# A change to a kernel

A Trainium2 kernel in raw Bass. Each change is traced through the code before it is run; then its result is given, and at the end why.

## The inputs

From the reference program:

~~~python
D_MODEL = 2048
BATCH = 1
SEQ = 256
DEPTH = 1
CHUNK = 64
H_A = 8
DK_A = 128
DV_A = 128
D_A = H_A * DK_A
H_B = 8
DH_B = 128
D_B = H_B * DH_B
N_PAST_CHUNKS = 8
BAND = N_PAST_CHUNKS + 1
REL_FUTURE = CHUNK - 1
REL_PAST = 2 * CHUNK - 1
N_REL = REL_FUTURE + REL_PAST + 1
D_FF = -(-8 * D_MODEL // (3 * 256)) * 256
N_IN = 4 * D_A + 3 * D_B + 2 * D_MODEL
EPS = 1e-6
HEAD_DIM = 128
MIX_WIDTH = D_MODEL
NSA_HEADS = MIX_WIDTH // 2 // HEAD_DIM
NSA_KV_GROUPS = 2
NSA_HPG = NSA_HEADS // NSA_KV_GROUPS
MOBA_HEADS = MIX_WIDTH // 2 // HEAD_DIM
CMP_LEN = 32
CMP_STRIDE = 16
CMP_HIDDEN = HEAD_DIM
SEL_LEN = 64
SEL_TOPK = 16
WINDOW = 512
MOBA_BLOCK = 256
MOBA_TOPK = 3
D_FF_2 = 4 * D_MODEL
ROPE_THETA = 10000.0
NSA_Q_CHUNK = 64
MOBA_Q_CHUNK = 16
NSA_Q_W = NSA_HEADS * HEAD_DIM
NSA_KV_W = NSA_KV_GROUPS * HEAD_DIM
NSA_GATE_W = 3 * NSA_HEADS
MOBA_W = MOBA_HEADS * HEAD_DIM
IN_WIDTHS = (NSA_Q_W,) + (NSA_KV_W,) * 6 + (NSA_GATE_W, MOBA_W, MOBA_W, MOBA_W)
def setup_inputs(seed=0):
    out = dict(first_inputs(seed))
    for name, value in second_inputs(seed + 1).items():
        if name != "x":
            out[name + "_2"] = value
    return out
def setup_inputs(seed=0):
    import zlib
    import numpy as np
    out = dict(_drawn_inputs(seed))
    spreads = {}
    factors = {'b_gate': 8.0,
     'norm_mix': 5.456,
     'norm_ffn': 15.317,
     'hgrn_lb_logits': 2.867,
     'hgrn_out_gain': 7.875,
     'q_gain': 8.0,
     'k_gain': 8.0,
     'rel_bias': 22.733,
     'b_ada_2': 12.529,
     'pre_norm_mix_2': 47.143,
     'post_norm_mix_2': 200.0,
     'cmp_k_pos_2': 64.0,
     'cmp_v_pos_2': 165.602,
     'pre_norm_ffn_2': 200.0,
     'post_norm_ffn_2': 200.0,
     'cmp_k_w1_2': 4.017,
     'cmp_k_w2_2': 4.114,
     'cmp_v_w1_2': 3.511,
     'cmp_v_w2_2': 2.873}
    for name, (base, spread) in spreads.items():
        noise = np.random.default_rng([zlib.crc32(name.encode()), seed]).standard_normal(out[name].shape)
        drawn = base * np.exp(spread * noise) if base else spread * noise
        out[name] = __import__('jax').numpy.asarray(drawn.astype(out[name].dtype))
    for name, factor in factors.items():
        out[name] = (out[name] * factor).astype(out[name].dtype)
    return out
~~~

## The kernel

This version passes the check below. Parts that the changes do not touch are left out, as marked.

~~~python
from contextlib import ExitStack
import numpy as np
import concourse.bass as bass
from concourse import mybir
F32 = mybir.dt.float32
F32R = mybir.dt.float32r
U8 = mybir.dt.uint8
ACT = mybir.ActivationFunctionType
ALU = mybir.AluOpType
AX = mybir.AxisListType
ds = bass.ds
P = 128
T = 256
TT = T // P
D = 2048
KT = D // P
H = 8
# ... lines 18 to 31 left out
KU = 2
GCOL = 512
UW = KU * GCOL
NRAW = 4
NSPLIT = 4
GT = GCOL // P
# ... lines 38 to 82 left out
PHASES = {}
def plan():
    v = g = 0
    for name, groups, units in (
            ("f", 2, 8), ("q", 2, 8), ("i", 2, 8), ("g", 2, 8), ("qb", 2, 8), ("kb", 2, 8), ("vb", 2, 8),
            ("gate_a", 4, 8), ("proj_a", 4, 4), ("gate_b", 4, 8), ("proj_b", 4, 4), ("out", 4, 8), ("ffn1", 66, 4),
            ("cmp_kv", 1, 8), ("qn", 2, 8), ("selwin", 2, 8), ("moba", 6, 8), ("wo", 8, 4), ("ffn2", 48, 4)):
        PHASES[name] = (v, g)
        v += groups * units
# ... lines 92 to 98 left out
ADA = {"q_i": [p for p in HALF if p < 32], "level": range(2, 96, 4), "gate_a": range(2, 32, 4), "gate_b": range(2, 32, 4),
       "out": (),
       "ffn1_first": (), "ffn1": THIRD, "qn": [p for p in HALF if p < 16], "moba": [p for p in HALF if p < 48], "wo": (),
       "ffn2_first": range(6, 16, 3), "ffn2": [p for p in EIGHTH if p < 32]}
class Place:
    def __init__(self):
        self.u = self.v = self.g = self.a = self.j = 0
        self.ou = self.ov = self.og = self.oa = 0
        self.at, self.ada, self.looping = 0, (), False
    def phase(self, name):
        self.at, self.ada = 0, ADA[name]
    def follows(self):
        self.at += 1
        return self.at - 1 in self.ada
    def past(self):
        self.u += 1
        self.j = (self.j + 1) % 8
        self.a += self.j == 0
        return self.j == 0
    def enter(self, i, u, v, g, a=0):
        self.ou, self.ov, self.og, self.oa, self.looping = i * u, i * v, i * g, i * a, True
    def leave(self, n, u, v, g, a=0):
        self.ou = self.ov = self.og = self.oa = 0
# ... lines 122 to 126 left out
def build(nc, A, out, scratch):
    with ExitStack() as ctx:
        def sb(name, shape, dt=F32):
            return ctx.enter_context(nc.sbuf_tensor(name, shape, dt))
        sems = {}
        def S(name):
            if name not in sems:
                sems[name] = ctx.enter_context(nc.semaphore(name))
            return sems[name]
# ... lines 136 to 143 stand in the diff
        cst = sb("cst", [P, N_CONST])
        col = sb("col", [P, N_COLS])
        lmask = sb("lmask", [P, N_LEVEL * P], U8)
        ssq = sb("ssq", [P, 4, TT])
        rs = sb("rs", [P, 6, TT])
        few = sb("few", [P, 4])
        q_scale, unused, tot = few[:, 0:1], few[:, 1:2], few[:, 2:4]
        lb = sb("lb", [P, 6, H])
        rr = sb("rr", [P, 3, 2 * H])
        crow = sb("crow", [P, D])
        part = sb("part", [P, 192])
        stage = sb("stage", [P, 8])
        mod = sb("mod", [P, 96])
        modA = sb("modA", [P, 4, KT])
        stat = sb("stat", [P, 4, 3, 2])
        gates = sb("gates", [P, TT, N_GATE])
        wgh = sb("wgh", [P, KT, N_GATE], F32R)
        wgl = sb("wgl", [P, KT, N_GATE], F32R)
        acc = ctx.enter_context(nc.psum_tensor("acc", [P, 2, 2 * GCOL], F32))
        W = ctx.enter_context(nc.psum_tensor("W", [P, 4, 512], F32))
        Wf = W[:].rearrange("p a b -> p (a b)")
        def blk(i, n=1):
            return arena[:, i * BLK:int((i + n) * BLK)]
        def tiles(ap, t=T):
            return ap.rearrange("p (k t) -> p k t", t=t)
# ... lines 169 to 175 left out
        x0 = tiles(blk(0, 2))
# ... lines 177 to 188 left out
        mT = tiles(blk(0, 2))
# ... lines 190 to 194 left out
        TH = H * P
# ... lines 196 to 213 left out
        def tokens(ap):
            return ap.rearrange("p (t n) -> p t n", t=TT)
        def cols(ap, c):
            return ap[:, :, c * GCOL:(c + 1) * GCOL]
        X = tokens(blk(2, 2))
        gtmp = blk(4, 0.5)
        gt2 = tokens(gtmp)
        act32 = blk(5)
        junk = blk(6).rearrange("p (c t n) -> p c t n", c=2, t=TT)
        O = tokens(blk(0, 2))
        OB = tokens(blk(8, 2))
# ... lines 225 to 230 stand in the diff
        vwin = arena[:, 2560:3072].rearrange("p (t n) -> p t n", t=TT)
        cx = blk(9)
        cxp = [y[:].rearrange("p a b -> p (a b)")[:, 0:60 * CMP_LEN].rearrange("p (l e c) -> p l e c", e=2, c=30)
               for y in (yH, yL)]
        hidP = W[0:60, 3, 0:256].rearrange("p (k n) -> p k n", k=2)
        hidS = W[:, 3, 256:316].rearrange("p (k c) -> p k c", k=2)
        hid = arena[:, 3072:3584].rearrange("p (k g c) -> p k g c", k=2, g=2)
# ... lines 238 to 243 left out
        turns = [blk(6)] * 5 + [blk(7)] * 4
        roped = [tokens(b[:, 0:1024]) for b in turns]
        swung = [tokens(b[:, 1024:2048]) for b in turns]
        wg = blk(7)[:, 0:KT * N_GATE].rearrange("p (k n) -> p k n", k=KT)
        w2 = blk(7)[:, 384:384 + 2 * P].rearrange("p (k n) -> p k n", k=2)
        rowT = arena[0:KT, 11 * BLK:11 * BLK + P]
# ... lines 250 to 284 left out
        def pair_src(p):
            return tiles(attended[p // 4])[:, p % 4 * 2:p % 4 * 2 + 2]
# ... lines 287 to 299 left out
        def _(sp):
            pl = Place()
            def load(src, shape=None, split=True):
                s = pl.u % NRAW
                if pl.u >= NRAW:
                    sp.wait_ge(S("unit_done"), pl.u + pl.ou - NRAW + 1)
                dst = raw[:, s].rearrange("p (k n) -> p k n", k=shape or KU)
                sp.dma_start(dst, src).then_inc(landed[s], 16)
                pl.u += 1
                if split and pl.follows():
                    m, k0 = (pl.a + pl.oa) * GT + pl.j // 2, pl.j % 2 * UW
# ... lines 311 to 314 left out
            def group(w, c0, units, k0=0):
                for u in range(units):
                    load(wv[w][:, k0 + u * KU:k0 + (u + 1) * KU, c0:c0 + GCOL])
# ... lines 318 to 324 left out
            for u in range(8):
                src = A["xT"].rearrange("(k p) t -> p k t", p=P)[:, KU * u:KU * (u + 1)]
                sp.dma_start(x0[:, KU * u:KU * (u + 1)], src).then_inc(S(f"x_in{u}"), 16)
# ... lines 328 to 411 left out
            def down(i):
# ... lines 413 to 434 left out
        def _(pool):
# ... lines 436 to 454 left out
            pool.dma_start(tiles(HK), src).then_inc(S("hk_in"), 16)
# ... lines 456 to 466 left out
            pool.wait_ge(S("h_mod_lo"), 8)
            pool.memset(hid.rearrange("p k g c -> p (k g c)"), 0.0).then_inc(S("zeroed"), 1)
            def row(n):
                pool.wait_ge(S("row_sb"), n + 1)
                pool.dma_start(bass.AP(scratch.tensor, 0, [[P, KT], [1, P]]), rowT).then_inc(S("row_out"), 16)
# ... lines 472 to 479 left out
            pool.wait_ge(S("h_mod_lo"), 16)
# ... lines 481 to 484 left out
        def _(act):
            pl = Place()
            def hi():
                s, v = pl.u % NRAW, pl.v % NSPLIT
                act.wait_ge(landed[s], 16 * (pl.u // NRAW + 1) + pl.ou * (16 // NRAW))
                if pl.v >= NSPLIT:
                    act.wait_ge(S("w_used"), pl.v + pl.ov - NSPLIT + 1)
                act.activation(whi[:, v], raw[:, s], ACT.Copy).then_inc(S("w_hi"), 1)
# ... lines 493 to 496 left out
            def group(units=8, hooks={}, begin=0):
                for u in range(begin, units):
                    hi()
                    if u in hooks:
                        hooks[u]()
                pl.g += 1
            def full(g, v):
                act.wait_ge(S("w_used"), v)
# ... lines 505 to 518 left out
            def norm_hi(k, c, h32):
                act.wait_ge(S("h_ready"), 4 * (k - 1) + c + 1)
                act.activation(hH[:, 4 * c:4 * c + 4], h32[:, 4 * c:4 * c + 4], ACT.Copy).then_inc(S("h_hi"), 1)
            def modulated(index, shift):
                for u in range(8):
# ... lines 524 to 528 left out
                    ins.then_inc(S("h_mod_hi"), 1)
# ... lines 530 to 550 left out
            def evac_sig(g, v, dst, sem):
# ... lines 552 to 559 left out
            def evac_copy(g, v, dst, sem, scaled=True):
# ... lines 561 to 589 left out
            def values_copy():
                act.wait_ge(S("i_mm"), 1)
                act.activation(iav[:, 1], Wf[:, 1024:2048], ACT.Copy).then_inc(S("i_in"), 1)
# ... lines 593 to 633 left out
            def head_square(k):
                def run():
                    src = (ob, qb, kb)[k]
                    if k == 0:
                        act.wait_ge(S("o_mm"), 1)
                        act.wait_ge(S("ext_out"), 16)
                        act.activation(ob, Wf, ACT.Copy).then_inc(S("o_in"), 1)
# ... lines 641 to 656 left out
            def head_copy(k):
                def run():
                    x, g = ((qb, q_scale), (kb, V("k_gain")))[k - 1]
                    act.wait_ge(S("hn_turn"), k + 1)
                    act.activation(backward(x) if k == 1 else x.rearrange("p (j t) -> p j t", t=P),
                                   Wf.rearrange("p (j t) -> p j t", t=P), ACT.Identity, scale=g).then_inc(S("hn_done"), 1)
# ... lines 663 to 675 left out
            def att(n, n0, n1):
                if n0 <= n - 3 < n1 and jobs[n - 3][7]:
# ... lines 678 to 682 left out
                    if n - 3 in pair_of:
                        p = pair_of[n - 3]
                        act.wait_ge(S("att_y"), 2 * p + 2)
                        if p == 0:
                            act.wait_ge(S("w_used"), PHASES["gate_b"][0])
                        if p == 8:
                            act.wait_ge(S("w_used"), PHASES["wo"][0])
                        act.activation(pair_dst(p, (yH, yH, hH)), pair_src(p), ACT.Copy).then_inc(S("pair_hi"), 1)
                if n0 <= n - 2 < n1:
# ... lines 692 to 696 left out
                    act.activation(pt2[:, m % 2, 0:width], W[:, 2, 0:width], ACT.Copy).then_inc(S("att_pt"), 1)
# ... lines 698 to 718 left out
            def merged_hi(c):
                act.wait_ge(S("w_used"), PHASES["proj_b"][0])
                act.wait_ge(S("m_turn"), c + 1)
                act.activation(hH[:, 4 * c:4 * c + 4], tiles(turned), ACT.Copy).then_inc(S("m_hi"), 1)
# ... lines 723 to 756 left out
            def hi_x1(c):
                def run():
                    act.wait_ge(S("w_used"), PHASES["out"][0] + 24 + 2 * c + 2)
# ... lines 760 to 777 left out
            def ffn_sig(g, vpos):
                act.wait_ge(S("w_used"), vpos)
# ... lines 780 to 783 left out
            def ffn1(begin, down, n):
                if down:
# ... lines 786 to 788 left out
                    act.wait_ge(S("w_used"), pl.v + pl.ov - 4)
                    act.activation(yH[:, 0:GT], tiles(turned), ACT.Copy).then_inc(S("ff_hi"), 1)
# ... lines 791 to 811 left out
            act.activation(yH[:, GT:], tiles(turned), ACT.Copy).then_inc(S("ff_hi"), 1)
# ... lines 813 to 824 left out
            act.activation(wgh[:], wg[:], ACT.Copy).then_inc(S("wg_hi"), 1)
            def values(g, v, dst):
                def run():
                    act.wait_ge(S("w_used"), v)
                    act.activation(dst, tokens(acc[:, g % 2])[:, :, T:], ACT.Copy).then_inc(S("kv_in"), 1)
                return run
            def headed(e, g, dst, width=1024):
                def run():
                    act.wait_ge(S("rope_turn"), e + 1)
                    act.activation(dst, acc[:, g % 2, 0:width], ACT.Copy).then_inc(S("headed"), 1)
# ... lines 835 to 838 left out
            def row_copy(n):
                def run():
                    act.wait_ge(S("row_mm"), n + 1)
                    act.activation(rowT, W[0:KT, 2, 0:P], ACT.Copy).then_inc(S("row_sb"), 1)
                return run
            group(hooks={3: values(gg, v2 + 8, roped[0][:, :, T:]), 6: headed(0, gg, blk(0, 0.5)), 7: row_copy(0)})
            def x_hi(kind):
                def run():
                    act.wait_ge(S("cx"), kind + 1)
                    src = cx[:, kind * 1024:kind * 1024 + 960].rearrange("p (l c) -> p l c", c=30)
                    act.activation(cxp[kind][:, :, 0], src, ACT.Copy).then_inc(S("cx_hi"), 1)
# ... lines 850 to 856 left out
            def gates_sig():
                act.wait_ge(S("gates_mm"), 1)
                act.activation(gateT, W[0:N_GATE, 2, 0:T], ACT.Sigmoid).then_inc(S("gates_sig"), 1)
# ... lines 860 to 907 left out
            gw, vw = PHASES["wo"][1], PHASES["wo"][0]
# ... lines 909 to 924 left out
            def square_o(c):
                def run():
                    act.wait_ge(S("o_sum"), c + 1)
# ... lines 928 to 932 left out
            pl.phase("ffn2_first")
            square_o(2)()
            root_table()
            def half_square(t):
                act.wait_ge(S("o_half"), t + 1)
# ... lines 938 to 955 left out
            hi()
            hi()
            hi()
            half_square(1)
            half_root(4, 0, 2)
            half_root(3, 1, 3)
            mixed_squares(1)
# ... lines 963 to 970 stand in the diff
                if prev:
                    act.wait_ge(S("w_used"), pl.v + pl.ov - 4)
                    turned_hi(n, 0, yH)
                for _ in range(3 - max(0, begin - 4)):
                    hi()
                if prev:
                    turned_hi(n, 1, yH)
                for _ in range(5):
                    hi()
# ... lines 980 to 986 stand in the diff
            def second(n, downs, last=False):
                if not downs:
                    pl.phase("ffn2")
                for _ in range(4):
# ... lines 991 to 997 stand in the diff
                        if last and u in (3, 7):
                            turned_hi(n + 1, u // 4, hH)
                    pl.g += 4
            up(6, 0, False)
            second(0, False)
            up(4, 1, True)
            second(1, True)
            with act.Fori(0, 2) as i:
                pl.enter(i, 72, 64, 12, 1)
                for r in (2, 3):
                    pl.phase("ffn2")
                    up(0, i * 2 + r, True)
                    second(i * 2 + r, True)
            pl.leave(2, 72, 64, 12, 1)
            for n in (6, 7):
                pl.phase("ffn2")
                up(0, n, True)
                second(n, True, last=n == 7)
# ... lines 1016 to 1021 left out
            for c, ahead in enumerate((4, 2, 0)):
                for _ in range(ahead):
                    hi()
                act.wait_ge(S("f2_sum"), 28 + c + 1)
                token_square(5, c, O)
            act.wait_ge(S("nm_sq"), 13)
            for t in range(TT):
                act.wait_ge(S("o_half"), 2 + t + 1)
                act.activation(junk[:, 1, t], cols(O, 3)[:, t], ACT.Square, accum_out=ssq[:, 3, t:t + 1])\
                   .then_inc(S("half_sq"), 1)
                act.wait_ge(S("half_tot"), 4 + t + 1)
                act.activation(rs[:, 5, t:t + 1], tot[:, t:t + 1], ACT.Sqrt, bias=epsc, scale=1.0 / D)\
                   .then_inc(S("half_root"), 1)
        @block.tensor
        def _(pe):
# ... lines 1037 to 1046 stand in the diff
                    v = pl.v % NSPLIT
                    def products(x, w, start, stop):
                        for k in range(KU):
                            kt = k0 + u * KU + k
                            first = start and u == 0 and k == 0
                            last = stop and u == units - 1 and k == KU - 1
                            wt = w[:, v, k * GCOL:(k + 1) * GCOL]
                            for t in range(TT):
                                ins = mm(a[:, t * GCOL:(t + 1) * GCOL], x[:, kt, t * P:(t + 1) * P], wt, first, last)
                        return ins
                    pe.wait_ge(S("w_hi"), pl.v + pl.ov + 1)
                    products(xh, whi, True, False)
                    if mid:
                        mid(u)
                    products(xl, whi, False, False)
                    pe.wait_ge(S("unit_done"), pl.u + pl.ou + 1)
                    products(xh, wlo, False, True).then_inc(S("w_used"), 1)
                    pl.u += 1
                    pl.v += 1
                    if pl.follows():
                        pl.past()
# ... lines 1068 to 1077 stand in the diff
                        def products(x, w, start, stop):
                            for k in range(KU):
                                kt = u * KU + k
                                first = start and u == 0 and k == 0
                                last = stop and u == units - 1 and k == KU - 1
                                ins = mm(a[:, t * GCOL:(t + 1) * GCOL], x[:, kt, t * P:(t + 1) * P],
                                         w[:, v, k * GCOL:(k + 1) * GCOL], first, last)
                            return ins
                        if t == 0:
                            if ready:
                                ready(u)
                            pe.wait_ge(S("w_hi"), pl.v + u + 1)
                        products(xh, whi, True, False)
                        products(xl, whi, False, False)
                        if t == 0:
                            pe.wait_ge(S("unit_done"), pl.u + u + 1)
                        products(xh, wlo, False, True).then_inc(S("w_used") if t else S("first_half"), 1)
                pl.u += units
                pl.v += units
                pl.g += 1
# ... lines 1098 to 1102 left out
            def turn(src, ps, sem):
                for m in range(GT):
                    for t in range(TT):
                        ins = pe.transpose(ps[:, m * T + t * P:m * T + (t + 1) * P], src[:, t, m * P:(m + 1) * P], ident)
                ins.then_inc(S(sem), 1)
            def row_turn(n, a):
                def run():
                    pe.wait_ge(S("row_cols"), n + 1)
                    pe.transpose(W[0:KT, 2, 0:P], modA[:, a], ident).then_inc(S("row_mm"), 1)
                return run
            def busy(n, bank=2):
                for _ in range(n):
                    mm(W[:, bank, 0:P], ident, ident, True, True)
            def modulated(index, k, rs_count, odd, summed, warm):
                def chunk(c):
                    def run():
# ... lines 1119 to 1121 left out
                        turn(cols(X, c), odd if c % 2 else turned, "h_turn")
# ... lines 1123 to 1128 left out
                for t in range(TT):
                    w = rs[:, k, t:t + 1].to_broadcast([P, P])
                    ins = pe.transpose(W[:, 2, t * P:(t + 1) * P], w, ident)
# ... lines 1132 to 1134 left out
            def mod_ready(index, part):
                def run(u):
                    pe.wait_ge(S(part), 8 * (index - 2) + u + 1)
                return run
# ... lines 1139 to 1276 left out
            def pair_ready(first):
                def run(u):
                    pe.wait_ge(S("pair_lo"), first + u + 1)
# ... lines 1280 to 1314 left out
            def ffn1(n, free, down, hooks={}):
                pl.phase("ffn1" if down else "ffn1_first")
                group(8, hH, hL, free[0:1], ready=None if down else h_ready(1, "h_hi"),
                      mid=None if down else h_ready(1, "h_lo"), hooks=hooks)
# ... lines 1319 to 1321 left out
            def down1(n, free, last=False):
                pe.wait_ge(S("ff_lo"), n)
                for g in range(4):
                    if g == 2 and not last:
                        turn_act(n + 1)
                    group(2, yH, yL, free[g:g + 1] if g < 2 else (("ff_sum", (n - 1) * 4 + g - 1),),
                          k0=GT if last else 0)
# ... lines 1329 to 1350 left out
            def cmp_unit(kind, u):
                def run():
                    if u == 0:
                        pe.wait_ge(S("cx_lo"), kind + 1)
                    pe.wait_ge(S("unit_done"), pl.u + 1)
# ... lines 1356 to 1361 left out
                    ins.then_inc(S("w_used"), 1)
# ... lines 1363 to 1365 left out
            def gates_mm():
                pe.wait_ge(S("wg_lo"), 1)
                for k in range(KT):
                    o = W[0:N_GATE, 2, 0:T]
                    mm(o, wgh[:, k], hH[:, k], k == 0, False)
                    mm(o, wgh[:, k], hL[:, k], False, False)
                    ins = mm(o, wgl[:, k], hH[:, k], False, k == KT - 1)
                ins.then_inc(S("gates_mm"), 1)
            def gates_turn():
                pe.wait_ge(S("gates_sig"), 1)
                for t in range(TT):
                    ins = pe.transpose(W[:, 2, t * N_GATE:(t + 1) * N_GATE], gateT[:, t * P:(t + 1) * P],
                                       ident[0:N_GATE, 0:N_GATE])
                ins.then_inc(S("gates_turn"), 1)
            def hidden_turn():
                pe.wait_ge(S("hid_rows"), 1)
                for kind in range(2):
                    mm(hidS[:, kind], hidR[:, kind], ident[0:60, 0:30], True, False)
                    ins = mm(hidS[:, kind], hidR[:, kind], ident[0:60, 30:60], False, True)
                ins.then_inc(S("hid_sum"), 1)
            def compressed():
                pe.wait_ge(S("hid_in"), 1)
                mm(W[:, 0, 0:T], w2[:, 0], hid[:, 0].rearrange("p g c -> p (g c)"), True, True)
                for g in range(2):
                    ins = mm(W[:, 0, T + g * P:T + (g + 1) * P], hid[:, 1, g], w2[:, 1], True, True)
                ins.then_inc(S("cmp_kv"), 1)
            also_sel = {0: gates_mm, 2: rope_turn(2, gg + 2), 5: gates_turn}
            hooks = {u: also(cmp_unit(u // 4, u % 4), also_sel.get(u, lambda: None)) for u in range(8)}
# ... lines 1394 to 1418 left out
            for i, at in enumerate(((2, 3), (0, 2, 3), (0, 2, 3), (0, 2, 3))):
                hooks = {}
                for u in at:
                    hooks[u] = slot(n, N_N, N_M)
                    n += 1
                group(4, yH, yL, frees[i:i + 1], ready=pair_ready(4), hooks=hooks)
            assert n == N_M + 3
            frees = (("wo_in", 3), ("wo_in", 4), ("o_sum", 1), ("o_sum", 2))
            pl.phase("wo")
            for i in range(3):
# ... lines 1429 to 1460 stand in the diff
            steps = [0]
            def then(ins):
                steps[0] += 1
                ins.then_inc(S("dve_step"), 1)
                dve.wait_ge(S("dve_step"), steps[0])
            def lo(n=1):
                for _ in range(n):
                    s, v = pl.u % NRAW, pl.v % NSPLIT
                    dve.wait_ge(S("w_hi"), pl.v + pl.ov + 1)
                    dve.tensor_tensor(wlo[:, v], raw[:, s], whi[:, v].bitcast(F32), ALU.subtract)\
                       .then_inc(S("unit_done"), 1)
                    pl.u += 1
                    pl.v += 1
                    if pl.follows():
                        ada_unit()
            def ada_unit():
                s = pl.u % NRAW
                dve.wait_ge(landed[s], 16 * (pl.u // NRAW + 1) + pl.ou * (16 // NRAW))
                n = pl.a * 8 + pl.j
                o = stage[:, pl.j:pl.j + 1] if pl.looping else part[:, n:n + 1]
                dve.tensor_tensor_reduce(raw[:, s], raw[:, s], crow[:, pl.j % 2 * UW:(pl.j % 2 + 1) * UW], 1.0, 0.0,
                                         ALU.mult, ALU.add, o).then_inc(S("unit_done"), 1)
                if pl.looping and pl.j == 7:
                    dve.wait_ge(S("unit_done"), pl.u + pl.ou + 1)
                    dve.tensor_copy(part[:, ds((pl.a + pl.oa) * 8, 8)], stage[:]).then_inc(S("staged"), 1)
                pl.past()
            def modulation(n, c0, c1, staged):
                dve.wait_ge(S("unit_done"), pl.u)
# ... lines 1489 to 1491 left out
                then(dve.tensor_tensor(mod[:, c0:c1], halves[:, :, 0], halves[:, :, 1], ALU.add))
                then(dve.tensor_tensor(mod[:, c0:c1], mod[:, c0:c1], V("b_ada", c1 - c0, c0), ALU.add))
            def scaled(a, gain, scale, add):
                return dve.scalar_tensor_tensor(out=modA[:, a], in0=mod[:, scale:scale + 16], scalar=add,
                                                in1=V(gain, 16), op0=ALU.add, op1=ALU.mult)
            def group(units=8, hooks={}, begin=0):
                for u in range(begin, units):
                    lo()
                    if u in hooks:
                        hooks[u]()
                pl.g += 1
            def token_total(k):
                dve.wait_ge(S("nm_sq"), 4 * k)
                dve.tensor_reduce(tot, ssq[:].rearrange("p c t -> p t c"), AX.X, ALU.add).then_inc(S("nm_tot"), 1)
# ... lines 1506 to 1509 left out
            def h_low(index, h32, c):
                dve.wait_ge(S("h_hi"), 4 * (index - 1) + c + 1)
                q = slice(4 * c, 4 * c + 4)
                dve.tensor_tensor(hL[:, q], h32[:, q], hH[:, q].bitcast(F32), ALU.subtract).then_inc(S("h_lo"), 1)
            def modulated(k, index, a, shift, odd):
                rsrow = blk(0)[:, 0:T]
                def evac(u):
                    dve.wait_ge(S("h_turn"), 4 * (index - 1) + u // 2 + 1)
                    ps = odd if u // 2 % 2 else turned
                    for j in (2 * u, 2 * u + 1):
                        ins = dve.scalar_tensor_tensor(out=h32[:, j], in0=ps[:, j % 4 * T:(j % 4 + 1) * T],
                                                       scalar=modA[:, a, j:j + 1], in1=rsrow,
                                                       op0=ALU.mult, op1=ALU.mult)
                    ins.then_inc(S("h_mod"), 1)
                def low(u):
                    dve.wait_ge(S("h_mod_hi"), 8 * (index - 2) + u + 1)
# ... lines 1526 to 1528 left out
                    ins.then_inc(S("h_mod_lo"), 1)
# ... lines 1530 to 1571 left out
            dve.tensor_tensor(lb[:, 1], l1, lb[:, 2], ALU.subtract).then_inc(S("lb_step"), 1)
# ... lines 1573 to 1644 left out
            def take(l):
# ... lines 1646 to 1649 left out
                for t in range(TT):
                    if l:
                        dims = [[P, H], [2 * b, P // (2 * b)], [1, b]]
                        at = t * b
                        dst = strided(ST, TH + P - 1, [[P, H], [-2 * b, P // (2 * b)], [-1, b]]) if t else strided(ST, b, dims)
                        mask = strided(lmask[:, (l + 1) * P:(l + 2) * P], at, [[0, H]] + dims[1:])
                    else:
                        dims = [[P, H], [1, P]]
                        at = t * TH
                        dst = by_tile(ST, t)
# ... lines 1660 to 1662 left out
            def diff(l):
                if l < N_PAIRED:
                    b = 1 << l
                    mid = strided(Cb, b - 1, [[TH + 1, TT], [2 * b, TH // (2 * b)], [0, b]])
# ... lines 1667 to 1669 left out
                else:
                    v = Cb[:, 0:TH].rearrange("p (h s) -> p h s", h=H)
                    dve.tensor_tensor(dec[:, 0:TH].rearrange("p (h s) -> p h s", h=H), v,
                                      v[:, :, P - 1:P].to_broadcast([P, H, P]), ALU.subtract).then_inc(S("c_diff"), 1)
# ... lines 1674 to 1678 left out
            def decayed(l):
                def run():
                    dve.wait_ge(S("c_exp"), l + 1)
                    k, q = dec[:, 0:TH], dec[:, TH:2 * TH]
                    if l < N_PAIRED:
# ... lines 1684 to 1686 left out
                        dve.tensor_tensor(q, q, later(qa, b), ALU.mult).then_inc(S("c_done"), 1)
                    else:
                        dve.tensor_tensor(k, k, ka[:, 0:TH], ALU.mult)
                        dve.tensor_tensor(q, q, qa[:, TH:2 * TH], ALU.mult).then_inc(S("c_done"), 1)
# ... lines 1691 to 1731 left out
            def gate_lin(n, dst):
                def run():
                    g = PHASES["gate_a"][1] + n if n < 4 else PHASES["gate_b"][1] + n - 4
                    v = PHASES["gate_a"][0] + 8 * (n + 1) if n < 4 else PHASES["gate_b"][0] + 8 * (n - 3)
                    dve.wait_ge(S("w_used"), v)
# ... lines 1737 to 1783 left out
            def pair_low(p):
                dve.wait_ge(S("pair_hi"), p + 1)
                dve.tensor_tensor(pair_dst(p, (yL, yL, hL)), pair_src(p), pair_dst(p, (yH, yH, hH)).bitcast(F32),
                                  ALU.subtract).then_inc(S("pair_lo"), 1)
            def slot(n, n0, n1):
                return lambda: att(n, n0, n1)
            def by_gate_a(i):
                def run():
                    m = cols(M, i)
                    dve.wait_ge(S("gate_in"), i + 1)
                    dve.wait_ge(S("w_used"), PHASES["proj_a"][0] + 4 * (i + 1))
                    dve.tensor_tensor(m, m, tokens(acc[:, (PHASES["proj_a"][1] + i) % 2]), ALU.mult).then_inc(S("pa_in"), 1)
                return run
            def by_gate_b(i):
                def run():
                    g, m = cols(sgb, i), cols(M, i)
                    dve.wait_ge(S("gate_in"), i + 5)
                    dve.wait_ge(S("w_used"), PHASES["proj_b"][0] + 4 * (i + 1))
                    dve.tensor_tensor(g, g, tokens(acc[:, (PHASES["proj_b"][1] + i) % 2]), ALU.mult).then_inc(S("pb_in"), 1)
                    dve.wait_ge(S("pb_in"), i + 1)
                    dve.wait_ge(S("pa_in"), i + 1)
                    dve.tensor_tensor(m, m, g, ALU.add).then_inc(S("merged"), 1)
# ... lines 1806 to 1814 left out
            def merged_low(c):
                q = slice(4 * c, 4 * c + 4)
                dve.wait_ge(S("m_hi"), c + 1)
                dve.tensor_tensor(hL[:, q], tiles(turned), hH[:, q].bitcast(F32), ALU.subtract).then_inc(S("m_lo"), 1)
# ... lines 1819 to 1822 left out
            def add_x(i):
                def run():
                    if i == 0:
                        dve.wait_ge(S("x_again"), 16)
                    dve.wait_ge(S("w_used"), PHASES["out"][0] + 8 * (i + 1))
                    x = cols(X, i)
                    dve.tensor_tensor(x, x, tokens(acc[:, (PHASES["out"][1] + i) % 2]), ALU.add).then_inc(S("x1"), 1)
# ... lines 1830 to 1856 left out
            def product_low(n, q=slice(0, GT)):
                dve.wait_ge(S("ff_hi"), n)
                dve.tensor_tensor(yL[:, q], tiles(turned), yH[:, q].bitcast(F32), ALU.subtract).then_inc(S("ff_lo"), 1)
            def add_down(g, n, v):
                dve.wait_ge(S("w_used"), v)
                dve.wait_ge(S("ff_sum"), (n - 1) * 4 + g) if not isinstance(n, int) or (n - 1) * 4 + g > 0 else None
                x = cols(X, g)
                dve.tensor_tensor(x, x, tokens(acc[:, (PHASES["ffn1"][1] + g) % 2]), ALU.add).then_inc(S("ff_sum"), 1)
            def ffn1(n, begin, before, down):
# ... lines 1866 to 1882 left out
                def gated(dst, a, sem):
# ... lines 1884 to 1894 left out
                dve.wait_ge(S("w_used"), here() - 4)
# ... lines 1896 to 1930 left out
            dve.tensor_tensor(wgl[:], wg, wgh[:].bitcast(F32), ALU.subtract).then_inc(S("wg_lo"), 1)
            def rotated(e, g, v, heads=GT):
                def run():
                    dve.wait_ge(S("w_used"), v)
# ... lines 1935 to 1947 left out
                    dve.tensor_tensor(r, r, w, ALU.add).then_inc(S("roped"), 1)
                return run
            def blocks(kind):
                def run():
# ... lines 1952 to 1958 left out
                    dve.tensor_tensor(o, src, pos, ALU.add).then_inc(S("cx"), 1)
# ... lines 1960 to 1967 left out
            def hidden_rows():
                dve.wait_ge(S("w_used"), PHASES["selwin"][0] + 16)
# ... lines 1970 to 2016 left out
            def wo_add(i):
                def run():
                    dve.wait_ge(S("wo_in"), i + 1)
                    dve.wait_ge(S("w_used"), PHASES["wo"][0] + 16 + 4 * (i + 1))
                    o = cols(O, i)
                    dve.tensor_tensor(o, o, tokens(acc[:, (PHASES["wo"][1] + i) % 2]), ALU.add).then_inc(S("o_sum"), 1)
                return run
            def by_row(c, summed, rows):
                def run():
# ... lines 2026 to 2028 left out
                    dve.tensor_tensor(cols(OB, c), cols(O, c), r, ALU.mult).then_inc(S("by_row"), 1)
                return run
            group(4, hooks={3: wo_add(0)})
            for i in range(2, 4):
                group(4, hooks={2: by_row(i - 2, ("o_sum", 0), 1), 3: wo_add(i - 1)})
            pl.phase("ffn2_first")
            modulation(20, 60, 80, 9)
            then(scaled(2, "pre_ffn", 64, 1.0))
            by_row(2, ("o_sum", 0), 1)()
            used = pl.v
            dve.wait_ge(S("wo_in"), 4)
            def half_sum(t):
                dve.wait_ge(S("w_used") if t else S("first_half"), used if t else 4)
                o = cols(O, 3)[:, t]
                dve.tensor_tensor(o, o, tokens(acc[:, (PHASES["wo"][1] + 3) % 2])[:, t], ALU.add).then_inc(S("o_half"), 1)
                dve.wait_ge(S("o_half"), t + 1)
                dve.tensor_tensor(cols(OB, 3)[:, t], o, rowB[:, 3 * GCOL:4 * GCOL], ALU.mult).then_inc(S("by_row"), 1)
            def half_total(t):
                dve.tensor_reduce(tot[:, t:t + 1], ssq[:, :, t], AX.X, ALU.add).then_inc(S("half_tot"), 1)
# ... lines 2048 to 2050 left out
            def mix(t):
                dve.wait_ge(S("by_row"), 3 + t + 1)
                for c in range(4):
                    x = cols(X, c)[:, t]
                    dve.scalar_tensor_tensor(out=x, in0=cols(OB, c)[:, t], scalar=rs[:, 3, t:t + 1], in1=x,
                                             op0=ALU.mult, op1=ALU.add).then_inc(S("x_mix"), 1)
# ... lines 2057 to 2069 left out
            half_rstd(4, 0, 2)
            half_rstd(3, 1, 3)
            dve.wait_ge(S("half_rs"), 3)
            mix(1)
            lo(1)
            dve.wait_ge(S("mix_sq"), 8)
            half_total(1)
            half_rstd(4, 1, 4, "rs_in")
# ... lines 2078 to 2094 stand in the diff
                    dve.wait_ge(S("f2_sum"), (n - 1) * 4 + g)
# ... lines 2096 to 2102 stand in the diff
                    pl.phase("ffn2")
                lo(max(0, 4 - begin))
                if before:
                    add_down2(3, n - 1, here() - 4)
                if down:
                    square_low(n, 0)
                lo(3 - max(0, begin - 4))
# ... lines 2110 to 2121 stand in the diff
                        add_down2(g, n, here() - 4)
                        if last and g < 2:
                            square_low(n + 1, g, hL, hH)
            ffn2(0, 6, False, False)
            ffn2(1, 4, False, True)
            with dve.Fori(0, 2) as i:
                pl.enter(i, 72, 64, 12, 1)
                for r in (2, 3):
                    ffn2(i * 2 + r, 0, True, True)
            pl.leave(2, 72, 64, 12, 1)
            ffn2(6, 0, True, True)
            ffn2(7, 0, True, True, last=True)
# ... lines 2134 to 2136 left out
            add_down2(3, 7, pl.v - 4)
            lo(4)
            add_down2(0, 8, pl.v - 4)
            lo(4)
            add_down2(1, 8, pl.v - 4)
            by_row(0, ("f2_sum", 28), 2)()
            lo(4)
            add_down2(2, 8, pl.v - 4)
# ... lines 2145 to 2151 stand in the diff
                o, by = cols(O, 3)[:, t], cols(OB, 3)[:, t]
                dve.tensor_tensor(o, o, last_acc[:, t], ALU.add).then_inc(S("o_half"), 1)
                dve.wait_ge(S("o_half"), 2 + t + 1)
                dve.tensor_tensor(by, o, last_row, ALU.mult).then_inc(S("by_row"), 1)
                dve.wait_ge(S("nm_sq"), 14)
                dve.wait_ge(S("half_sq"), 2 + t + 1)
                dve.tensor_reduce(tot[:, t:t + 1], ssq[:, :, t], AX.X, ALU.add).then_inc(S("half_tot"), 1)
                dve.wait_ge(S("half_root"), 4 + t + 1)
# ... lines 2160 to 2162 left out
                for c in range(4):
                    x = cols(X, c)[:, t]
                    dve.scalar_tensor_tensor(out=x, in0=cols(OB, c)[:, t], scalar=rs[:, 5, t:t + 1], in1=x,
                                             op0=ALU.mult, op1=ALU.add).then_inc(S("x_done"), 1)
# ... lines 2167 to 2195 left out
~~~

## The check

Each version is built for the chip and then run in the instruction-level simulator with its race detector on. The run must end, and the outputs must be finite and agree with the reference within bounds. A version can fail by a data race, a semaphore race, a deadlock, NaN or inf, wrong values, a read of memory that it has not written, or a refusal by the build. The simulator fills memory that was never written with NaN and refuses most reads of bytes that still belong to an earlier tile.

## Change 1, to the kernel above

~~~diff
--- before.py
+++ after.py
@@ -136,8 +136,8 @@
         raw = sb("raw", [P, NRAW, UW])
         whi = sb("whi", [P, NSPLIT, UW], F32R)
         wlo = sb("wlo", [P, NSPLIT, UW], F32R)
-        hH = sb("hH", [P, KT, T], F32R)
-        hL = sb("hL", [P, KT, T], F32R)
+        hHL = sb("hHL", [P, 2, KT, T], F32R)
+        hH, hL = hHL[:, 0], hHL[:, 1]
         yH = sb("yH", [P, H, T], F32R)
         yL = sb("yL", [P, H, T], F32R)
         arena = sb("arena", [P, 11 * BLK + BLK // 2])
@@ -225,6 +225,12 @@
         rowB = blk(7)
         h32 = tiles(blk(4, 2))
         turned = Wf[:, 0:2 * GCOL]
+        UP = [W[:], acc[:].rearrange("p a (b n) -> p (a b) n", n=GCOL)]
+        DOWN = [Wf[:, 0:2 * GCOL], Wf[:, 2 * GCOL:], acc[:, 0], acc[:, 1]]
+        def act_turned(n, h):
+            if isinstance(n, int) and n == 1:
+                return tiles(acc[:, (PHASES["ffn2"][1] + h) % 2])
+            return tiles(act32[:, h * 1024:(h + 1) * 1024])
         kvc = tiles(blk(0, 0.5))
         ksel, kwin = tiles(arena[:, 1024:1536]), tiles(arena[:, 1536:2048])
         vsel = arena[:, 2048:2560].rearrange("p (t n) -> p t n", t=TT)
@@ -963,8 +969,16 @@
             half_root(4, 1, 4)
             modulated(3, 48)
             def turned_hi(n, h, dst):
-                act.wait_ge(S("f2_turn"), 2 * n - 1 + h)
-                act.activation(dst[:, 4 * h:4 * h + 4], tiles(turned), ACT.Copy).then_inc(S("f2_hi"), 1)
+                if isinstance(n, int) and n == 1:
+                    act.wait_ge(S("f2_turn"), h + 1)
+                else:
+                    act.wait_ge(S("f2_act"), 2 * n - 1 + h)
+                act.activation(dst[:, 4 * h:4 * h + 4], act_turned(n, h), ACT.Copy).then_inc(S("f2_hi"), 1)
+            def first_part(n, h):
+                if isinstance(n, int) and n == 0:
+                    act.activation(gtmp, acc[:, (pl.g + h) % 2], ACT.Relu).then_inc(S("f2_relu"), 1)
+                else:
+                    act.activation(tiles(gtmp), UP[h][:, :, T:], ACT.Copy).then_inc(S("f2_relu"), 1)
             def up(begin, n, prev):
                 for u in range(begin, 4):
                     hi()
@@ -980,7 +994,7 @@
                 act.wait_ge(S("w_used"), pl.v + pl.ov - 4)
                 if prev:
                     act.wait_ge(S("f2_act"), 2 * n)
-                act.activation(gtmp, acc[:, pl.g % 2], ACT.Relu).then_inc(S("f2_relu"), 1)
+                first_part(n, 0)
                 for _ in range(4):
                     hi()
                 pl.g += 2
@@ -991,7 +1005,7 @@
                     hi()
                 act.wait_ge(S("w_used"), pl.v + pl.ov - 4)
                 act.wait_ge(S("f2_act"), 2 * n + 1)
-                act.activation(gtmp, acc[:, (pl.g + 1) % 2], ACT.Relu).then_inc(S("f2_relu"), 1)
+                first_part(n, 1)
                 if downs:
                     for u in range(12):
                         hi()
@@ -1037,10 +1051,10 @@
             pl = Place()
             def mm(o, l, r, start, stop):
                 return pe.matmul(o, l, r, start=start, stop=stop, skip_group_check=True)
-            def group(units, xh, xl, free, k0=0, ready=None, mid=None, hooks={}):
+            def group(units, xh, xl, free, k0=0, ready=None, mid=None, hooks={}, a=None):
                 for name, value in free:
                     pe.wait_ge(S(name), value)
-                a = acc[:, pl.g % 2]
+                a = acc[:, pl.g % 2] if a is None else a
                 for u in range(units):
                     if ready:
                         ready(u)
@@ -1068,10 +1082,34 @@
                     if u in hooks:
                         hooks[u]()
                 pl.g += 1
-            def halved_group(units, xh, xl, free, ready=None):
+            def turned_group(units, o, free, hooks={}):
                 for name, value in free:
                     pe.wait_ge(S(name), value)
-                a = acc[:, pl.g % 2]
+                for u in range(units):
+                    v = pl.v % NSPLIT
+                    pe.wait_ge(S("w_hi"), pl.v + pl.ov + 1)
+                    for k in range(KU):
+                        for c in range(GT):
+                            mm(o[:, c].rearrange("p (e t) -> p e t", e=2),
+                               whi[:, v, k * GCOL + c * P:k * GCOL + (c + 1) * P], hHL[:, :, u * KU + k],
+                               u == 0 and k == 0, False)
+                    pe.wait_ge(S("unit_done"), pl.u + pl.ou + 1)
+                    for k in range(KU):
+                        for c in range(GT):
+                            ins = mm(o[:, c, 0:T], wlo[:, v, k * GCOL + c * P:k * GCOL + (c + 1) * P], hH[:, u * KU + k],
+                                     False, u == units - 1 and k == KU - 1)
+                    ins.then_inc(S("w_used"), 1)
+                    pl.u += 1
+                    pl.v += 1
+                    if pl.follows():
+                        pl.past()
+                    if u in hooks:
+                        hooks[u]()
+                pl.g += 1
+            def halved_group(units, xh, xl, free, ready=None, a=None):
+                for name, value in free:
+                    pe.wait_ge(S(name), value)
+                a = acc[:, pl.g % 2] if a is None else a
                 for t in range(TT):
                     for u in range(units):
                         v = (pl.v + u) % NSPLIT
@@ -1429,32 +1467,33 @@
                 group(4, hH, hL, frees[i:i + 1], ready=pair_ready(8))
             halved_group(4, hH, hL, frees[3:4], ready=pair_ready(8))
             later3 = modulated(3, 4, 3, acc[:, (PHASES["ffn2"][1] + 1) % 2], ("x_mix", (5, 6, 7, 8)), (16, 10, 8))
-            def turn_square(n, h):
-                pe.wait_ge(S("f2_act"), 2 * n - 1 + h)
-                if h:
-                    pe.wait_ge(S("f2_lo"), 2 * n - 1)
-                turn(tokens(act32[:, h * 1024:(h + 1) * 1024]), turned, "f2_turn")
+            def turn_first(h):
+                pe.wait_ge(S("f2_act"), 1 + h)
+                turn(tokens(act32[:, h * 1024:(h + 1) * 1024]), acc[:, (PHASES["ffn2"][1] + h) % 2], "f2_turn")
             def down2(n, free, hooks={}, last=False):
                 pe.wait_ge(S("f2_lo"), 2 * n)
                 for g in range(3 if last else 4):
-                    group(4, hH if last else yH, hL if last else yL,
-                          free[g:g + 1] if g < 2 else (("f2_sum", (n - 1) * 4 + g - 1),), hooks=hooks.get(g, {}))
+                    group(4, hH if last else yH, hL if last else yL, free[g], hooks=hooks.get(g, {}), a=DOWN[g])
                 if last:
-                    halved_group(4, hH, hL, (("f2_sum", (n - 1) * 4 + 2),))
-            def ffn2(n, free, down, last=False):
-                pl.phase("ffn2" if down else "ffn2_first")
-                turns = {1: lambda: turn_square(n, 0), 4: lambda: turn_square(n, 1)} if down else later3
-                group(8, hH, hL, free[0:1], ready=None if down else mod_ready(3, "h_mod_hi"),
-                      mid=None if down else mod_ready(3, "h_mod_lo"), hooks=turns)
-                group(8, hH, hL, free[1:2])
-                if down:
-                    hooks = {0: {2: lambda: turn_square(n + 1, 0)}, 1: {3: lambda: turn_square(n + 1, 1)}} if last else {}
-                    down2(n, (("f2_relu", 2 * n + 1), ("f2_relu", 2 * n + 2)), hooks)
-            ffn2(0, (("o_sum", 3), ("o_half", 2)), False)
-            ffn2(1, (("f2_relu", 1), ("f2_relu", 2)), True)
-            for n in range(2, 8):
-                ffn2(n, (("f2_sum", 4 * n - 5), ("f2_sum", 4 * n - 4)), True, last=n == 7)
-            down2(8, (("f2_sum", 27), ("f2_sum", 28)), {0: {0: row_turn(1, 3)}}, last=True)
+                    halved_group(4, hH, hL, free[3], a=DOWN[3])
+            def ffn2(n):
+                pl.phase("ffn2")
+                if n > 1:
+                    first, second = (("f2_sum", 4 * n - 6),), (("f2_sum", 4 * n - 4),)
+                else:
+                    first, second = (), (("f2_act", 2), ("f2_lo", 2))
+                hooks = {1: lambda: turn_first(0), 4: lambda: turn_first(1)} if n == 1 else {}
+                turned_group(8, UP[0], first, hooks=hooks)
+                turned_group(8, UP[1], second)
+                w_free, acc_free = (("f2_act", 2 * n + 1),), (("f2_act", 2 * n + 2),)
+                down2(n, (w_free, w_free, acc_free, acc_free))
+            pl.phase("ffn2_first")
+            group(8, hH, hL, (("o_sum", 3),), ready=mod_ready(3, "h_mod_hi"), mid=mod_ready(3, "h_mod_lo"), hooks=later3)
+            group(8, hH, hL, (("o_half", 2),))
+            for n in range(1, 8):
+                ffn2(n)
+            down2(8, ((("f2_sum", 25),), (("f2_sum", 26), ("row_sb", 2)), (("f2_sum", 27),), (("f2_sum", 28),)),
+                  {0: {0: row_turn(1, 3)}}, last=True)
         @block.vector
         def _(dve):
             pl = Place()
@@ -2078,17 +2117,19 @@
             dve.wait_ge(S("rs_in"), 3)
             dve.wait_ge(S("x_mix"), 8)
             modulated(4, 3, 2, 48, acc[:, (PHASES["ffn2"][1] + 1) % 2])
-            def square(n):
-                i = n[0]
-                dve.wait_ge(S("f2_relu"), n[1])
-                if not isinstance(n[1], int) or n[1] > 2:
-                    dve.wait_ge(S("f2_turn"), n[1] - 2)
+            def square(i, n, turned):
+                dve.wait_ge(S("f2_relu"), 2 * n + i + 1)
                 o = act32[:, i * 1024:(i + 1) * 1024]
-                dve.tensor_tensor(o, gtmp, gtmp, ALU.mult).then_inc(S("f2_act"), 1)
+                if turned:
+                    then(dve.tensor_tensor(tiles(o), UP[i][:, :, 0:T], tiles(gtmp), ALU.add))
+                    dve.scalar_tensor_tensor(out=o, in0=o, scalar=0.0, in1=o, op0=ALU.max, op1=ALU.mult)\
+                       .then_inc(S("f2_act"), 1)
+                else:
+                    dve.tensor_tensor(o, gtmp, gtmp, ALU.mult).then_inc(S("f2_act"), 1)
             def square_low(n, h, lo=yL, hi=yH):
                 q = slice(4 * h, 4 * h + 4)
                 dve.wait_ge(S("f2_hi"), 2 * n - 1 + h)
-                dve.tensor_tensor(lo[:, q], tiles(turned), hi[:, q].bitcast(F32), ALU.subtract).then_inc(S("f2_lo"), 1)
+                dve.tensor_tensor(lo[:, q], act_turned(n, h), hi[:, q].bitcast(F32), ALU.subtract).then_inc(S("f2_lo"), 1)
             def add_down2(g, n, v):
                 dve.wait_ge(S("w_used"), v)
                 if not isinstance(n, int) or (n - 1) * 4 + g > 0:
@@ -2096,7 +2137,7 @@
                 else:
                     dve.wait_ge(S("zeroed"), 3)
                 o = cols(O, g)
-                dve.tensor_tensor(o, o, tokens(acc[:, (PHASES["ffn2"][1] + g) % 2]), ALU.add).then_inc(S("f2_sum"), 1)
+                dve.tensor_tensor(o, o, tokens(DOWN[g]), ALU.add).then_inc(S("f2_sum"), 1)
             def ffn2(n, begin, before, down, last=False):
                 here = lambda: pl.v + pl.ov
                 if down and not begin:
@@ -2110,12 +2151,12 @@
                 if down:
                     square_low(n, 1)
                 lo(5)
-                square((0, 2 * n + 1))
+                square(0, n, down)
                 lo(4)
                 if not down:
                     pl.phase("ffn2")
                 lo(4)
-                square((1, 2 * n + 2))
+                square(1, n, down)
                 if down:
                     for g in range(3):
                         lo(4)
@@ -2145,7 +2186,7 @@
             by_row(1, ("f2_sum", 28), 2)()
             by_row(2, ("f2_sum", 28), 2)()
             dve.wait_ge(S("f2_sum"), 31)
-            last_acc = tokens(acc[:, (PHASES["ffn2"][1] + 3) % 2])
+            last_acc = tokens(DOWN[3])
             last_row = rowB[:, 3 * GCOL:4 * GCOL]
             for t in range(TT):
                 dve.wait_ge(S("w_used") if t else S("first_half"), pl.v if t else 8)
~~~

### Trace

1. The hunks, in order.
 - hH and hL become the halves of one tensor hHL [P, 2, KT, T].
 - UP names W (4 banks) and acc (4 banks). DOWN names W 0-1, W 2-3, acc 0 and acc 1. act_turned picks acc for n = 1 and act32 otherwise.
 - ScalarE: turned_hi waits f2_turn or f2_act. first_part does Relu for n = 0, otherwise copies `UP[h][:, :, T:]` to gtmp.
 - TensorE: group and halved_group take a target `a`. turned_group is new. turn_square becomes turn_first, and the down2 and ffn2 waits are rewritten.
 - VectorE: square gains a turned form with two instructions, `then(...)` and a scalar_tensor_tensor. square_low, add_down2 and last_acc use the new names.

2. Shapes. acc [P, 2, 1024] as `p (a b) n` is [P, 4, 512], one bank per c. `o[:, c]` viewed as (e t) is 2 × 256 columns, and hHL[:, :, kt] is [P, 2, 256], so 512 columns go out, one bank. The start flag falls once per bank, at u = 0, k = 0, and covers all 512 columns. The wlo matmuls then add into columns 0:T of the same bank. Columns 0:T hold whi·xh + wlo·xh and columns T: hold whi·xl. The sum of both is the wanted product, already transposed.

3. Arithmetic in square. `tiles(o) = UP[i][:, :, 0:T] + tiles(gtmp)` has one PSUM input and one SBUF input, which satisfies the Trainium skill's PSUM page (at most one tensor input from PSUM). Then max(o, 0)·o is relu squared. act32 half i is [P, 4, 256], matching yH[:, 4h:4h+4]. The values are right if the second instruction sees the first one's output.

4. First trip, n = 0 and n = 1. Does turn_first overwrite an acc half still being read? It waits f2_act 1 + h, and square(h, 0) follows the Relu of that half through f2_relu. The n = 1 copies and square_low read acc, and `second` for n = 1 waits f2_act 2 and f2_lo 2, so UP[1] starts after them. UP[0] has no wait at n = 1. Group n = 0 waited on h_mod_hi and h_mod_lo for all 8 units, which follow the reads of the turned W data.

5. Middle trip, n = 3. add_down2 leaves f2_sum at 4(n-1)+g+1, so down 2 gives 5, 6, 7, 8. UP[0] waits 4n-6 = 6, so W is free. UP[1] waits 4n-4 = 8, so acc is free. down2(3) waits f2_act 7 for W and 8 for acc, which are square(0, 3) and square(1, 3). ScalarE reads UP before f2_relu, so its read is covered too. Reuse of gtmp is guarded by f2_act 2n and 2n + 1. The PSUM hand-over is ordered.

6. act32 reuse. The wait on f2_turn is gone. square(0, n) comes after square_low(n, 1), which waits f2_hi 2n, so ScalarE has read both halves. VectorE's own reads come before the last of the 8 units of UP[0]: TensorE waits unit_done for that unit and raises w_used, ScalarE waits that w_used before `first_part(n, 0)`, and square waits f2_relu. Those waits close the write-after-read side.

7. Deadlock for n ≥ 2? first_part(n, 0) needs 8 units of up, up needs f2_sum 4n-6 from the earlier ffn2, and down needs f2_act 2n + 1, issued after lo(5). The f2_act 2n + 2 needed by g = 2 comes after lo(4) twice, whose units need only w_used from up. No cycle shows.

8. Last trip, down2(8). f2_sum is 25 to 28 for its four targets. row_turn writes W bank 2 after unit 0 of g = 0, when only 25 has been waited. Can add_down2(1, 7) still be reading banks 2-3? row_turn waits row_cols 2, whose producer is left out. If that producer needs the last ADA units, it follows add_down2(1, 7) on VectorE. `("row_sb", 2)` guards the later DOWN[1] write, but where ScalarE makes row_copy(1) is also left out. Neither point is decided by printed lines.

9. The new `then` in square: does its wait hold inside the hardware loop? The helper is
 `steps[0] += 1`, `ins.then_inc(S("dve_step"), 1)`, `dve.wait_ge(S("dve_step"), steps[0])`.
 steps[0] is a Python number fixed while the code is emitted. `with dve.Fori(0, 2) as i:` emits its body once and runs it twice. The body has r = 2, 3 with two turned squares each, so four `then` calls.

10. Values, with s the count before the loop. Trip 0 waits s+1, s+2, s+3, s+4, and each is met only by its own instruction. At the end dve_step is s+4. Trip 1 runs the same constants: the first addition waits for s+1 while dve_step is already s+4, so the wait passes at once. The other three pass the same way. The other waits in the loop carry an offset (`pl.ou`, `pl.ov`, or an n containing `i * 2 + r`); this one carries none. Nothing printed resets dve_step or corrects steps[0] at `pl.leave`.

11. What follows the open wait? The scalar_tensor_tensor reads `o` (in0 and in1), which the tensor_tensor directly in front of it wrote. Does one queue order them? The Trainium skill's Vector engine page says the drain between VectorE instructions does not make a same-engine read-after-write safe: the tail of a tile just written was read stale with no semaphore. The kernel's neighbours treat it so too: half_sum waits o_half on its own write, and by_gate_b waits pb_in. No instruction stands between the two.

12. After the loop dve_step is s+8 and steps[0] is s+4, so n = 6 and n = 7 wait s+5 to s+8, all already met. The trip 1 squares (n = 4, 5) and those of n = 6, 7 are therefore unordered on act32. Later `then` calls inherit the same lag.

13. Weighing. The semaphore has one incrementing engine, so the visible fault is the unordered read of act32 rather than a contest between increments. It occurs on every schedule in trip 1, ahead of the undecided places in step 8. If values did come out stale they would be wrong, but the race detector should meet the access pair first. The forecast is a data race on act32 between the addition and the squaring in the second trip.

Verdict before the run: it fails with a data race (chance of passing: 8 in 100).

### Result

The version failed with a data race.

~~~text
RaceCondition: Single-core race (core 0)
READ(arena) without proper synchronization with prior op WRITE(arena) which is DVE instruction #1949, but this READ is only synchronized with DVE instructions through #1943.
Prior Instruction I-19814 : DVE TensorTensor wait:S[f2_relu]>=R[DVE_tmp_19811] out=[dt.float32@arena_set+10240:[[23552, 128], [1, 1024]]] in=[dt.float32@W_set:[[2048, 128], [512, 4], [1, 256]], dt.float32@arena_set+8192:[[23552, 128], [1, 1024]]] op=AluOpType.add  update:S[dve_step]++1
Current Instruction I-19816 : DVE TensorScalarPtr wait:S[dve_step]>=117 out=[dt.float32@arena_set+10240:[[23552, 128], [1, 1024]]] in=[dt.float32@arena_set+10240:[[23552, 128], [1, 1024]], 0, dt.float32@arena_set+10240:[[23552, 128], [1, 1024]]] op0=AluOpType.max reverse0=False op1=AluOpType.mult reverse1=False apply_transpose=False is_tensor_scalar_addr=False is_scalar_tensor_tensor=True is_tensor_tensor_scan=False negate_second_output=False  update:S[f2_act]++1
~~~

## Trying a fix

Steps 9 to 11 found it. The message's constant 117 is step 10's s+1; arena_set+10240 is half 0 of `act32`, so the pair is `square(0, 4, True)` in trip 1. A per-square count built from `n`, on its own semaphore, makes the wait move and removes step 12's lag.

~~~diff
--- before.py
+++ after.py
@@ -2122,5 +2122,6 @@
                 o = act32[:, i * 1024:(i + 1) * 1024]
                 if turned:
-                    then(dve.tensor_tensor(tiles(o), UP[i][:, :, 0:T], tiles(gtmp), ALU.add))
+                    dve.tensor_tensor(tiles(o), UP[i][:, :, 0:T], tiles(gtmp), ALU.add).then_inc(S("f2_add"), 1)
+                    dve.wait_ge(S("f2_add"), 2 * n - 1 + i)
                     dve.scalar_tensor_tensor(out=o, in0=o, scalar=0.0, in1=o, op0=ALU.max, op1=ALU.mult)\
                        .then_inc(S("f2_act"), 1)
~~~

The turned squares start at n = 1, so `2 * n - 1 + i` runs 1, 2, 3 up to 14, one per addition, inside the loop as well as after it. `then` is no longer emitted in the loop, so later `dve_step` counts agree. The risk is one more semaphore, and the last trip, where `row_turn` and `row_sb` rest on left-out lines; their likely order is sound. Chance of passing: 80 in 100.

The patched version passed the check.

The run confirms that the moving count orders the addition before the squaring on each trip; the patched version was not run on a chip. It cures the fault and gives up nothing of the change but one more semaphore. The forecast says `row_turn` rests on left-out lines. Its wait on banks 2-3 is printed: `pe.wait_ge(S("f2_lo"), 2 * n)` in `down2(8)` follows `add_down2(1, 7)`. The producer of `row_cols`, for which `row_turn` also waits, and the place of `row_copy(1)` are left out.

## Why change 1 failed

On a semaphore that keeps counting, a wait in a hardware loop for work of the same trip holds after the first trip only if its value moves with the trip; that follows from the code and the message. Before the change `square` was one instruction reading `gtmp`, with no `then` in it. Harm on a chip is unclear: the Trainium skill's Vector engine page reports a stale tail read right after its write, while here both instructions run through all 1024 columns from the start.

The trace in hindsight. The forecast was right, and steps 9 to 11 decided it: the Python count, the four calls in a body run twice, and the squaring that reads the addition's output. Step 8 has a false statement: it says that neither of its points is decided by printed lines, but the first is. `down2(8)` begins with `pe.wait_ge(S("f2_lo"), 2 * n)`, and the 16th f2_lo comes from `square_low(8, 1)`, which VectorE issues after `add_down2(1, 7)`, so banks 2-3 have been read before row_turn writes bank 2. The place of row_copy(1), like the producer of row_cols, does rest on lines left out; the patched version keeps those lines and the simulator accepted them, which settles nothing for a chip. What step 6 says of ScalarE's reads holds only from n = 2: at n = 1 ScalarE reads acc, and it is TensorE that has read act32, which f2_hi 2 follows through f2_turn. Step 10 rests partly on no reset of dve_step standing in the left-out lines; the race reported behind a constant wait agrees with it.

To carry over. When a wait is added inside a hardware loop, as when an instruction is split in two, check whether its value follows the loop register: a helper that counts in Python emits the same number every trip, and unless the semaphore is set back between trips, from the second trip on the wait orders none of that trip's work.
